# A change to a kernel

A Trainium2 kernel in Tile. Each change is traced through the code before it is run; then its result is given, and at the end why.

## The inputs

From the reference program:

~~~python
D_MODEL = 2048
BATCH = 1
SEQ = 512
DEPTH = 1
CHUNK = 64
LEFT_CHUNKS = 8
BAND = LEFT_CHUNKS + 1
D_MIX = D_MODEL
D_ATTN = D_MIX // 2
D_CONV = D_MIX - D_ATTN
HEAD_DIM = 64
N_HEADS = D_ATTN // HEAD_DIM
REL_CLIP = 256
N_REL = 2 * REL_CLIP + 1
CONV_WIDTH = 3
D_IN_PROJ = 3 * D_ATTN + 3 * D_CONV
N_GROUPS = 4
EXPERTS_PER_GROUP = 8
N_EXPERTS = N_GROUPS * EXPERTS_PER_GROUP
TOP_K_INNER = 2
D_EXPERT = 512
MOE_BLOCK = 128
EPS = 1e-6
NEG_INF = -1e30
kernel_name = "hymba_chunk_attn_shortconv_hiermoe"
_drawn_inputs = setup_inputs
def setup_inputs(seed: int = 0) -> dict:
    key = jax.random.key(seed)
    ks = jax.random.split(key, 18)
    f32 = jnp.float32
    nrm = lambda k, shape, sc: (jax.random.normal(k, shape, f32) * sc).astype(f32)
    return {
        "x": nrm(ks[0], (BATCH, SEQ, D_MODEL), 1.0),
        "norm1": 1.0 + nrm(ks[1], (DEPTH, D_MODEL), 0.02),
        "w_in": nrm(ks[2], (DEPTH, D_MODEL, D_IN_PROJ), D_MODEL ** -0.5),
        "rel_bias": nrm(ks[3], (DEPTH, N_HEADS, N_REL), 0.1),
        "conv_w": nrm(ks[4], (DEPTH, CONV_WIDTH, D_CONV), CONV_WIDTH ** -0.5),
        "g_out_attn": 1.0 + nrm(ks[5], (DEPTH, D_ATTN), 0.02),
        "g_out_conv": 1.0 + nrm(ks[6], (DEPTH, D_CONV), 0.02),
        "w_out": nrm(ks[7], (DEPTH, D_MIX, D_MODEL), D_MIX ** -0.5),
        "norm2": 1.0 + nrm(ks[8], (DEPTH, D_MODEL), 0.02),
        "w_router_group": nrm(ks[9], (DEPTH, D_MODEL, N_GROUPS), D_MODEL ** -0.5),
        "b_router_group": nrm(ks[10], (DEPTH, N_GROUPS), 0.01),
        "w_router_expert": nrm(ks[11], (DEPTH, D_MODEL, N_EXPERTS), D_MODEL ** -0.5),
        "b_router_expert": nrm(ks[12], (DEPTH, N_EXPERTS), 0.01),
        "w_gate": nrm(ks[13], (DEPTH, N_EXPERTS, D_MODEL, D_EXPERT), D_MODEL ** -0.5),
        "w_up": nrm(ks[14], (DEPTH, N_EXPERTS, D_MODEL, D_EXPERT), D_MODEL ** -0.5),
        "w_down": nrm(ks[15], (DEPTH, N_EXPERTS, D_EXPERT, D_MODEL), D_EXPERT ** -0.5),
        "norm_final": 1.0 + nrm(ks[16], (D_MODEL,), 0.02),
    }
def setup_inputs(seed=0):
    import zlib
    import numpy as np
    out = dict(_drawn_inputs(seed))
    spreads = {}
    factors = {'g_out_attn': 2.93,
     'g_out_conv': 3.88,
     'norm2': 2.875,
     'b_router_group': 6.654,
     'b_router_expert': 7.548,
     'norm_final': 2.907}
    for name, (base, spread) in spreads.items():
        noise = np.random.default_rng([zlib.crc32(name.encode()), seed]).standard_normal(out[name].shape)
        drawn = base * np.exp(spread * noise) if base else spread * noise
        out[name] = __import__('jax').numpy.asarray(drawn.astype(out[name].dtype))
    for name, factor in factors.items():
        out[name] = (out[name] * factor).astype(out[name].dtype)
    return out
~~~

## The kernel

This version passes the check below. Parts that the changes do not touch are left out, as marked.

~~~python
from contextlib import ExitStack
import numpy as np
import concourse.bass as bass
import concourse.tile as tile
from concourse import mybir
from concourse._compat import with_exitstack
from concourse.masks import make_identity
F32 = mybir.dt.float32
F32R = mybir.dt.float32r
BF = mybir.dt.bfloat16
I32 = mybir.dt.int32
AF = mybir.ActivationFunctionType
ALU = mybir.AluOpType
AX = mybir.AxisListType
PSUM = bass.MemoryType.PSUM
P = 128
S = 512
D = 2048
KT = D // P
NT = S // P
H = 16
DH = 64
NE = 32
NG = 4
# ... lines 25 to 38 stand in the diff
    _OFF[_k] = (_n, _n + _w)
    _n += _w
NSM = _n
@with_exitstack
def tile_hymba_moe_layer(ctx, tc, xr, xT, smalls, wr, b3, wv, wt, wo, wgu, wd, out):
    nc = tc.nc
    def pool(stack, name, bufs=1, space=None, side="left"):
        kw = dict(name=name, bufs=bufs, reuse_waits="tile", side=side)
        if space is not None:
            kw["space"] = space
        return stack.enter_context(tc.tile_pool(**kw))
    cs = pool(ctx, "cs")
    sm = cs.tile([P, NSM], F32, name="sm")
    def smc(k):
        a, b = _OFF[k]
        return sm[:, a:b]
    ident = cs.tile([P, P], F32, name="ident")
# ... lines 56 to 64 left out
    rs2 = cs.tile([P, NT], F32, name="rs2")
    def rsqrt(dst, src, scale, w):
        nc.vector.tensor_scalar(dst, src, scale, EPS, ALU.mult, ALU.add)
        nc.gpsimd.tensor_tensor(dst, dst, mhalf[:, 0:w], ALU.pow)
    p3p = pool(ctx, "p3p")
# ... lines 70 to 110 left out
    nc.vector.tensor_scalar(esel, smc("eidx"), smc("ecol"), None, ALU.is_equal)
# ... lines 112 to 118 left out
    for _ in range(3):
# ... lines 120 to 129 left out
    def load_first():
        raw = wrp.tile([P, 4, S], F32, name="raw", tag="raw", bufs=2)
        ws = []
        for k, n in ((0, 1), (1, 1), (2, 2)):
            nc.sync.dma_start(xTr[:, k:k + n, :], xT[:, k:k + n, :])
            nc.sync.dma_start(raw[:, k:k + n, :], wv[0, 0, :, k:k + n, :])
            if k % 2 == 0:
                ws.append([whp.tile([P, 2, S], F32R, name=m, tag=m, bufs=3) for m in ("whi", "wlo")])
# ... lines 138 to 157 left out
        for _ in range(min(n, len(fill))):
# ... lines 159 to 161 left out
    def proj_v(b):
        ps = [pp.tile([P, S], F32, name="pp", tag="pp") for _ in range(NT)]
        for c in range(4):
# ... lines 165 to 171 left out
            for hf in range(2):
                w = ws[hf] if first else split_w(raw[:, 2 * hf:2 * hf + 2, :], [P, 2, S])
                for j in range(2):
                    kt = 4 * c + 2 * hf + j
# ... lines 176 to 183 left out
    def proj_t(hb, nfill=None):
        ps = [pp.tile([P, S], F32, name="pp", tag="pp") for _ in range(2)]
        raws = [load_w(wt[hb, c], [P, 8, 256]) for c in range(2)]
        ws = [split_w(raws[0][:, 0:4, :], [P, 4, 256])]
        for s4 in range(4):
# ... lines 189 to 192 left out
            for j in range(4):
                kt = 4 * s4 + j
# ... lines 195 to 243 left out
    def attention(g, L1, R1, R2):
        seq = []
        for c in range(2):
# ... lines 247 to 252 left out
            for i in range(NT):
                for par in range(2):
                    box = []
# ... lines 256 to 266 left out
    for g in range(4):
        L1, R1, R2 = [], [], []
        ps = proj_t(g, FR)
# ... lines 270 to 279 left out
        ps = proj_t(4 + g, FR)
        drain_fill()
        for c in range(2):
            tmp = ap.tile([P, S], F32, name="tmp", tag="tmp", bufs=2)
            nc.vector.tensor_tensor(tmp, ps[c], rstdB, ALU.mult)
            for par in range(2):
                lo, hi = 64 * par, 64 * par + 64
                r1 = ap.tile([P, S], F32R, name="R1", tag="R1", bufs=4)
                r2 = ap.tile([P, S], F32R, name="R2", tag="R2", bufs=4)
# ... lines 289 to 303 left out
    for hb in range(4):
        us, ys = [], []
        ps = proj_t(8 + hb, FR)
# ... lines 307 to 310 left out
        ps = proj_t(12 + hb, FR)
# ... lines 312 to 323 left out
        ps = proj_t(16 + hb)
        if hb == 3:
# ... lines 326 to 328 left out
            mixAs = ExitStack()
            map_ = pool(mixAs, "map", side="right")
            mC, mA = [None] * 4, [None] * 4
# ... lines 332 to 349 left out
    X = xp.tile([P, NT, D], F32, name="X")
    bt = pool(ctx, "bt")
# ... lines 352 to 358 left out
    psR = pool(psB, "psR", bufs=1, space=PSUM, side="right")
# ... lines 360 to 363 left out
        sps = psR.tile([P, 2 * NT], F32, name="tr", tag="tr")
# ... lines 365 to 373 left out
    eye2 = bt.tile([P, 64], F32, name="eye2")
    nc.vector.tensor_tensor(eye2, ident[:, 0:64], ident[:, 64:P], ALU.add)
    def out_half(db, k, m, tail=None):
        ps = [psP.tile([P, S], F32, name="po", tag="po") for _ in range(NT)]
        raws = [load_w(wo[db, 2 * k + c], [P, 4, S]) for c in range(2)]
        ws = [split_w(raws[0][:, 0:2, :], [P, 2, S])]
        def prods(t, ct):
            for n, (a, bb) in enumerate(PASS):
                nc.tensor.matmul(ps[t], m[ct // 2][a][:, ct % 2, P * t:P * t + P], ws[ct // 2][bb][:, ct % 2, :],
                                 start=ct == 0 and n == 0, stop=ct == 7 and n == 2)
        def add(t):
            xs = X[:, t, S * db:S * db + S]
            nc.vector.scalar_tensor_tensor(xs, ps[t], sac[:, 4 * k + t:4 * k + t + 1], xs, ALU.mult, ALU.add)
        for s2 in range(4):
            if s2 < 3:
                o = 2 * ((s2 + 1) % 2)
                ws.append(split_w(raws[(s2 + 1) // 2][:, o:o + 2, :], [P, 2, S]))
            if tail is None or s2 < 2:
                for ct in (2 * s2, 2 * s2 + 1):
                    for t in range(NT):
                        prods(t, ct)
            if db == 0 and k == 0 and s2 == 0:
                norms()
                load_b()
        for t in range(NT):
            if tail is not None:
                prods(t, 4)
                prods(t, 5)
                tail(t, 0)
                prods(t, 6)
# ... lines 404 to 428 stand in the diff
        chunks.setdefault(e, []).extend(load_e(wgu[e, c] if c < 8 else wd[e, c - 8]) for c in cs)
# ... lines 430 to 442 stand in the diff
                tr = psR.tile([P, S], F32, name="tr", tag="tr")
                for t in range(NT):
                    nc.tensor.transpose(tr[:, P * t:P * t + P], X[:, t, P * (kt + q):P * (kt + q) + P], ident)
                xt2.append(bt.tile([P, S], F32, name="x1T", tag="x1T", bufs=2))
                nc.scalar.copy(xt2[q], tr)
# ... lines 448 to 459 stand in the diff
    lps = psR.tile([P, NT, 64], F32, name="lps", tag="tr")
    lg = rp.tile([P, NT, 36], F32, name="lg")
    OHk = [rp.tile([P, NT, NE], BF, name=f"o{k}") for k in range(2)]
    mm = [rp.tile([P, NT], F32, name=f"m{k}") for k in range(3)]
    OH = rp.tile([P, NT, NE], BF, name="OH")
# ... lines 465 to 470 stand in the diff
        for q in range(4):
            nc.tensor.transpose(tr[:, q, :], X[:, t, P * (12 + q):P * (13 + q)], ident)
        xts[t] = bt.tile([P, 4, P], F32, name="x1T", tag="x1T", bufs=2)
        nc.vector.tensor_copy(xts[t][:, 0:2, :], tr[:, 0:2, :])
        nc.scalar.copy(xts[t][:, 2:4, :], tr[:, 2:4, :])
    def first_max(m, src, n):
        o = rp.tile([P, n], F32, name="o", tag=f"o{n}", bufs=2)
        v = rp.tile([P, 1], F32, name="v", tag="v", bufs=4)
        nc.vector.tensor_reduce(m, src, AX.X, ALU.max)
        nc.vector.scalar_tensor_tensor(o, src, m, smc("desc")[:, NE - n:NE], ALU.is_equal, ALU.mult)
        nc.vector.tensor_reduce(v, o, AX.X, ALU.max)
        return o, v
    def route(t):
# ... lines 484 to 487 left out
        nc.vector.scalar_tensor_tensor(l, lps[:, t, 0:36], rs2[:, t:t + 1], smc("rb"), ALU.mult, ALU.add)
        o, v = first_max(mm[0][:, t:t + 1], l[:, 0:4], 4)
        nc.vector.tensor_scalar(o, o, v, OUT, ALU.is_lt, ALU.mult)
        em = rp.tile([P, 2, NE], F32, name="em", tag="em", bufs=2)
        nc.vector.tensor_tensor(em[:, 0, :].rearrange("p (g e) -> p g e", g=4),
                                l[:, 4:36].rearrange("p (g e) -> p g e", g=4),
                                o.unsqueeze(2).to_broadcast([P, 4, 8]), ALU.add)
        o1, o2 = OHk[0][:, t, :], OHk[1][:, t, :]
        o, v = first_max(mm[1][:, t:t + 1], em[:, 0, :], NE)
        nc.vector.tensor_scalar(o1, o, v, None, ALU.is_equal)
        nc.vector.scalar_tensor_tensor(em[:, 1, :], o1, OUT, em[:, 0, :], ALU.mult, ALU.add)
        o, v = first_max(mm[2][:, t:t + 1], em[:, 1, :], NE)
        nc.vector.tensor_scalar(o2, o, v, None, ALU.is_equal)
        nc.vector.tensor_tensor(OH[:, t, :], o1, o2, ALU.add)
# ... lines 502 to 504 left out
    with tc.manual_schedule(engines={mybir.EngineType.PE}):
        out_half(3, 1, mC, tail)
        x1_rows(NT - 1)
        route(NT - 1)
    mixCs.close()
    dense.close()
    er1 = pool(ctx, "er1", side="right")
    er2 = pool(ctx, "er2", side="right")
    ylp = pool(ctx, "ylp")
    wk = pool(ctx, "wk")
    prefetch(1, 4, 5)
    for c, pl, tag, n in ((6, ylp, "Yl", 1), (7, wk, "xg", 2)):
        w = pl.tile([P, D], F32, name="w", tag=tag, bufs=n)
# ... lines 518 to 524 stand in the diff
    psX = pool(ctx, "psX", space=PSUM)
    def rt(shape, name, dt=F32, keep=False):
        return (wk if keep else rtp).tile(shape, dt, name=name)
    iota1 = smc("iota1")
    g2b = smc("g2")
    def select(blocks, col):
        n = sum(w for w, _, _ in blocks)
        Sm = wk.tile([P, NT, n], F32, name="Sm", tag="Sm", bufs=2)
        for w, o, c in blocks:
            nc.vector.tensor_tensor(Sm[:, :, o:o + w], iota1[:, 0:w].unsqueeze(1).to_broadcast([P, NT, w]),
                                    col(c).to_broadcast([P, NT, w]), ALU.is_equal)
        return Sm
    rkp = psL.tile([P, NT, NE], F32, name="rkp", tag="lg")
    RW = rt([P, NT, 2, NE], "RW", keep=True)
    RK, wtok = RW[:, :, 0, :], RW[:, :, 1, :]
    Sm = wk.tile([P, NT, 2 * SLOT], F32, name="Sm", tag="Sm", bufs=2)
    xg = wk.tile([P, KT, 2 * SLOT], F32, name="xg", tag="xg", bufs=2)
    def first_gather(pss, k0, t):
        for i, ps in enumerate(pss):
            for q in range(4):
                kt = k0 + 4 * i + q
                nc.tensor.matmul(ps[:, q, :], X[:, t, P * kt:P * kt + P], Sm[:, t, :],
                                 start=t == 0 and q == 0, stop=t == NT - 1 and q == 3)
            if t == NT - 1:
                kt = k0 + 4 * i
                nc.vector.tensor_tensor(xg[:, kt:kt + 4, :], ps,
                                        g2b[:, kt:kt + 4].unsqueeze(2).to_broadcast([P, 4, P]), ALU.mult)
    with tc.manual_schedule(engines={mybir.EngineType.PE}):
        xps = [psX.tile([P, 4, P], F32, name="xps", tag="gx", bufs=3) for _ in range(2)]
        def rank(t):
# ... lines 555 to 557 left out
            nc.vector.scalar_tensor_tensor(RK[:, t, :], rkp[:, t, :], 1.0, OH[:, t, :], ALU.add, ALU.mult)
            return nc.vector.tensor_tensor(Sm[:, t, :].rearrange("p (e s) -> p e s", e=2),
                                    iota1.unsqueeze(1).to_broadcast([P, 2, SLOT]),
                                    RK[:, t, 0:2].unsqueeze(2).to_broadcast([P, 2, SLOT]), ALU.is_equal)
        rank(0)
        rank(1)
        first_gather(xps, 0, 0)
        rank(2)
        first_gather(xps, 0, 1)
        first_gather(xps[0:1], 0, 2)
# ... lines 568 to 587 stand in the diff
            todo.pop(0)()
    def gate_up(xg, blocks, ch, fill, pre=None):
        pss = [psX.tile([P, S], F32, name="gu", tag="gx", bufs=3) for _ in blocks]
        for c in range(8):
            w = ch[c].rearrange("p (j g f) -> p j g f", j=2, g=2)
            if pre is not None:
                pre(c)
            for (n, o, _), ps in zip(blocks, pss):
                for j in range(2):
                    for g in range(2):
                        r = 64 * g if n == SLOT else 64 * j + 32 * g
                        q = 2 * c + j if n == SLOT else c
                        nc.tensor.matmul(ps[r:r + n, :], xg[:, 2 * c + j, o:o + n], w[:, j, g, :],
                                         start=q == 0, stop=q == (KT - 1 if n == SLOT else 7))
            run(fill if isinstance(fill, int) else fill[c])
        return pss
    def act1(n, ps, rcol):
        sg = bt.tile([n, S], F32, name="sg", tag="junk", bufs=1)
        if n == SLOT:
            a = bt.tile([SLOT, S], F32, name="a", tag="r1", bufs=1)
            nc.scalar.activation(sg, ps[0:64, :], AF.Silu, scale=rcol[0:64])
            nc.vector.scalar_tensor_tensor(a, ps[64:128, :], rcol[64:128], sg, ALU.mult, ALU.mult)
            return a
        g2 = bt.tile([SLOT, S], F32, name="g2t", tag="x1T", bufs=2)
        a = g2[0:32, :]
        nc.scalar.copy(g2, ps[64:128, :])
        nc.vector.tensor_tensor(sg, ps[0:32, :], g2[0:32, :], ALU.add)
        nc.scalar.activation(sg, sg, AF.Silu, scale=rcol[0:32])
        nc.vector.tensor_tensor(a, ps[32:64, :], g2[32:64, :], ALU.add)
        nc.vector.scalar_tensor_tensor(a, a, rcol[0:32], sg, ALU.mult, ALU.mult)
        return a
    def act2(n, a):
        tp = psM.tile([P, 4, n], F32, name="mp", tag="cb", bufs=3)
        for f in range(4):
            nc.tensor.transpose(tp[:, f, :], a[:, P * f:P * f + P], ident[0:n, 0:n])
        aT = wk.tile([P, 4, n], F32, name="aT", tag="aT", bufs=2)
        nc.scalar.copy(aT, tp)
        return aT
    def down(parts, ch, Yh, Yl, mid):
        ws = [ch[8 + db].rearrange("p (f c) -> p f c", f=4) for db in range(4)]
        def block(n, r0, aT, wc, db):
            k = P // n
            ps = psX.tile([P, 256], F32, name="dn", tag="dn", bufs=2)
# ... lines 631 to 635 left out
            for q in range(k):
                c0 = 512 * db + 256 * q
                src, wq = ps[n * q:n * q + n, :], wc[n * q:n * q + n]
                nc.scalar.activation(Yh[r0:r0 + n, c0:c0 + 256], src, AF.Copy, scale=wq)
                nc.vector.scalar_tensor_tensor(Yl[r0:r0 + n, c0:c0 + 256], src, wq,
                                               Yh[r0:r0 + n, c0:c0 + 256].bitcast(F32), ALU.mult, ALU.subtract)
        for db in range(4):
            if db == 2:
                run(mid)
            for p in parts:
                if p[0] == SLOT or db % 2:
                    block(*p, db if p[0] == SLOT else db - 1)
    def slot_t(Sm, w):
        tp = psM.tile([w, S], F32, name="mp", tag="cb", bufs=3)
        for t in range(NT):
            nc.tensor.transpose(tp[:, P * t:P * t + P], Sm[:, t, :], ident)
# ... lines 652 to 673 stand in the diff
    xe = rt([P, NE], "xe", keep=True)
    xtot = rt([P, 1], "xtot", keep=True)
    ctl = rt([1, NE + 1], "ctl", I32, keep=True)
# ... lines 677 to 685 stand in the diff
        for t in range(NT):
            nc.tensor.matmul(cntp, onesb, OH[:, t, :], start=t == 0, stop=t == NT - 1)
        cnt, key, cmp = (rt([P, NE], n) for n in ("cnt", "key", "cmp"))
        keyc, rankc = rt([P, 1], "keyc"), rt([P, 1], "rankc")
        cntc = rt([P, 1], "cntc")
        nc.vector.tensor_copy(cnt, cntp)
        nc.vector.scalar_tensor_tensor(key, cnt, 32.0, smc("rev"), ALU.mult, ALU.add)
        nc.vector.tensor_tensor(cmp, key, esel, ALU.mult)
# ... lines 694 to 700 stand in the diff
        nc.vector.tensor_reduce(cntc, cnt, AX.X, ALU.add)
        return cntc
    def by_tokens():
        tp = psR.tile([64, S], F32, name="rwt", tag="tr")
        for t in range(NT):
            nc.tensor.transpose(tp[:, P * t:P * t + P], RW[:, t, :, :].rearrange("p k e -> p (k e)"), ident)
        T = rt([64, S], "RWT")
        nc.scalar.copy(T, tp)
        return T
    def by_place(cntc, T):
        pl = psL.tile([P, NT + 1, 2, NE], F32, name="pl", tag="lg")
# ... lines 712 to 718 stand in the diff
        nc.vector.tensor_copy(npos, pl[:, NT, 1, :])
    def weights():
        gs = rt([P, NT], "gs")
        gd = rt([P, NT, 4], "gd")
        w1 = rt([P, NT], "w1")
        w2 = rt([P, NT], "w2")
        nc.vector.tensor_tensor(gd, lg[:, :, 0:4], mm[0].unsqueeze(2).to_broadcast([P, NT, 4]), ALU.subtract)
        nc.scalar.activation(gd, gd, AF.Exp)
        nc.vector.tensor_reduce(gs, gd, AX.X, ALU.add)
        nc.vector.tensor_tensor(w2, mm[2], mm[1], ALU.subtract)
        nc.scalar.activation(w2, w2, AF.Exp)
        nc.vector.scalar_tensor_tensor(w1, w2, 1.0, gs, ALU.add, ALU.mult)
        nc.vector.reciprocal(w1, w1)
# ... lines 732 to 762 stand in the diff
    def first(c):
        if c in (2, 4):
            ps = psX.tile([P, 4, P], F32, name="xps", tag="gx", bufs=3)
            for t in range(NT):
                first_gather([ps], 4 * c // 2 + 4, t)
        if c == 1:
            box["cntc"] = counts()
            box["rhs"] = weights()
        if c == 3:
            box["T"] = by_tokens()
        if c == 4:
            by_place(box["cntc"], box["T"])
        if c == 5:
            box["WT"] = slots(box["rhs"])
        if c == 7:
            slots_by_place(box["WT"])
    with tc.manual_schedule(engines={mybir.EngineType.PE}), tc.issue_after(sel_end.ins):
        ps_first, = gate_up(xg, [(SLOT, 0, 0)], chunks[0], 0, first)
    rstack.close()
    psB.close()
    psM = pool(ctx, "psM", space=PSUM, side="right")
    yhp = pool(ctx, "yhp")
    def sq3(ap2, a):
        return ap2.rearrange("p (a b) -> p a b", a=a)
    def pick(dst, m, row, sc, a):
        nc.vector.tensor_tensor(sc, m, row.unsqueeze(1).to_broadcast([P, a, NE]), ALU.mult)
        nc.vector.tensor_reduce(dst, sc, AX.X, ALU.add)
    def order():
        for k in range(4):
            nc.vector.tensor_copy(W32[32 * k:32 * k + 32, 0:NE - LIGHT], WRv[0:32, 0, LIGHT:NE])
        for j, h in enumerate(HEAVY):
# ... lines 794 to 799 stand in the diff
                                smc("thr").unsqueeze(1).to_broadcast([P, NE, 8]), ALU.is_gt)
# ... lines 801 to 808 stand in the diff
        rm = bt.tile([P, NT, 2, SLOT], F32, name="rm", tag="r1", bufs=1)
# ... lines 810 to 816 stand in the diff
    def ytile():
        Yh = yhp.tile([P, D], F32R, name="Yh", tag="Yh", bufs=1)
        Yl = ylp.tile([P, D], F32R, name="Yl", tag="Yl", bufs=1)
        return Yh, Yl
    def overflow_tables():
        nonlocal ovt
        ovt = bt.tile([P, 4, NT * NOV], F32, name="ovt", tag="ovt", bufs=1)
        RKo, Wo = (sq3(ovt[:, k, :], NT) for k in range(2))
        ta = yhp.tile([P, D], F32, name="ta", tag="Yh", bufs=1)
        tb = ylp.tile([P, D], F32, name="tb", tag="Yl", bufs=1)
        cmp = sq3(ta[:, 0:1024], NE)
        EO, df = sq3(ta[:, 1024:1536], NOV), sq3(ta[:, 1536:2048], NOV)
        ge, mo = sq3(tb[:, 0:512], NOV), sq3(tb[:, 512:1024], NOV)
        st, ob, eo = tb[:, 1024:1056], tb[:, 1056:1072], tb[:, 1072:1088]
        nc.vector.tensor_tensor(cmp, eidx.unsqueeze(1).to_broadcast([P, NE, NE]),
                                eidx.unsqueeze(2).to_broadcast([P, NE, NE]), ALU.is_lt)
        pick(st, cmp, xe, cmp, NE)
        oi = eidx[:, 0:NOV].unsqueeze(2).to_broadcast([P, NOV, NE])
        nc.vector.tensor_tensor(df, oi, st.unsqueeze(1).to_broadcast([P, NOV, NE]), ALU.subtract)
        nc.vector.tensor_tensor(EO, df, xe.unsqueeze(1).to_broadcast([P, NOV, NE]), ALU.is_lt)
        nc.vector.tensor_scalar(ge, df, 0.0, None, ALU.is_ge)
        nc.vector.tensor_tensor(EO, EO, ge, ALU.mult)
        nc.vector.scalar_tensor_tensor(df, df, float(SLOT), cap.unsqueeze(1).to_broadcast([P, NOV, NE]),
                                       ALU.mult, ALU.add)
        nc.vector.tensor_tensor(df, df, EO, ALU.mult)
        nc.vector.tensor_reduce(ob, df, AX.X, ALU.add)
        pick(eo, EO, perm, df, NOV)
        nc.vector.tensor_copy(ovi, eo[0:1, :])
        for t in range(NT):
            pick(RKo[:, t, :], EO, RWv[:, t, 0, :], mo, NOV)
            nc.vector.tensor_tensor(RKo[:, t, :], RKo[:, t, :], ob, ALU.subtract)
            pick(Wo[:, t, :], EO, RWv[:, t, 1, :], mo, NOV)
# ... lines 849 to 870 stand in the diff
            nc.vector.tensor_copy(arr[:, :, 0:NOV - 1], tmp[:, :, 0:NOV - 1])
        tmpi = wk.tile([1, NOV], I32, name="shi", tag="shi", bufs=1)
        nc.vector.tensor_copy(tmpi[:, 0:NOV - 1], ovi[:, 1:NOV])
        nc.vector.tensor_copy(ovi[:, 0:NOV - 1], tmpi[:, 0:NOV - 1])
    def overflow():
        nblk = nc.values_load(ctl[0:1, NE:NE + 1], min_val=0, max_val=NOV - 1,
                              skip_runtime_bounds_check_because="1024 picks fill at most 15 further blocks of 64")
        with tc.If(nblk > 0):
            overflow_tables()
            with tc.For_i(0, nblk):
                overflow_block()
            for t in range(NT):
                for db in range(4):
                    sumsq_f(t, db)
    def full(c, o):
        return c, [(SLOT, o, c)]
    def half(c, o):
        return c, [(32, o, c)]
    mids = [i for i in range(2, LIGHT) if i not in HEAVY]
# ... lines 890 to 896 stand in the diff
        return [[0, 1], [2, 3]] if len(unit) == 4 else [[i] for i in range(len(unit))]
    loads = [(u[i][0], c) for u in units for g in groups(u) for cs in (range(8), range(8, 12)) for i in g for c in cs]
    loads = loads[:6] + loads[8:]
    regs = {}
    used = [0]
    def pump(n):
# ... lines 903 to 909 stand in the diff
                e = slice(pos, pos + 1)
            else:
                if pos not in regs:
                    regs[pos] = nc.sync.value_load(ctl[0:1, pos:pos + 1], min_val=0, max_val=NE - 1)
                e = bass.ds(regs[pos], 1)
            src = wgu[e, c] if c < 8 else wd[e, c - 8]
            chunks.setdefault(pos, []).append(load_e(src.rearrange("o p f -> (o p) f")))
    nfb = None
    ssf = rt([P, NT, 4], "ssf", keep=True)
    rsf = rt([P, NT], "rsf", keep=True)
    prev = []
    def sumsq_f(t, db, src=None):
        jnk = bt.tile([P, S], F32, name="jnk", tag="junk", bufs=1)
        nc.scalar.activation(jnk, ACC[:, t, S * db:S * db + S] if src is None else src, AF.Square, accum_out=ssf[:, t, db:db + 1])
    def rcol(c):
        return WRv[:, 1, c:c + 1]
    def wcol(n, c):
        return WRv[:, 0, c:c + 1] if n == SLOT else W32[:, c - LIGHT:c - LIGHT + 1]
    def rkcol(c):
# ... lines 929 to 937 stand in the diff
        Sm, xg, gu_ = cur
        cur = None
# ... lines 940 to 958 stand in the diff
            acts = []
            for i in turn:
                e, blocks = units[p][i]
                if p == 0 and i == 0:
                    pss = [ps_first]
                    order()
                    cur = rows(1)
                else:
                    pss = gate_up(xg, blocks, chunks[e], plan[i][0], pre)
                pump(8 if p or i else 6)
                acts.append([act1(n, ps, rcol(c)) for (n, _, c), ps in zip(blocks, pss)])
            for i, act in zip(turn, acts):
# ... lines 971 to 985 stand in the diff
        run(len(todo))
# ... lines 987 to 993 stand in the diff
                for r in (0, SLOT):
                    nc.tensor.matmul(tp[r:r + SLOT, P * t:P * t + P], Sm[:, t, SLOT * i:SLOT * i + SLOT], ident,
                                     start=True, stop=True)
            ST = bt.tile([P, S], F32R, name="ST", tag="x1T", bufs=2)
            nc.vector.tensor_copy(ST, tp)
            return ST
        def down1(db, aT, wc, ch, Y):
            w = ch[8 + db].rearrange("p (f c) -> p f c", f=4)
            ps = psX.tile([P, 256], F32, name="dn", tag="dn", bufs=2)
# ... lines 1003 to 1006 left out
            for hh in range(2):
                sl = slice(512 * db + 256 * hh, 512 * db + 256 * hh + 256)
                src, wh = ps[64 * hh:64 * hh + 64, :], wc[64 * hh:64 * hh + 64]
                nc.scalar.activation(Y[0:64, sl], src, AF.Copy, scale=wh)
                nc.vector.scalar_tensor_tensor(Y[64:128, sl], src, wh, Y[0:64, sl].bitcast(F32),
                                               ALU.mult, ALU.subtract)
        def comb1(ST, Y, t, db):
            sl = slice(S * db, S * db + S)
            cb = psM.tile([P, S], F32, name="cb", tag="cb", bufs=3)
            nc.tensor.matmul(cb, ST[:, P * t:P * t + P], Y[:, sl], start=True, stop=True)
            nc.vector.tensor_tensor(ACC[:, t, sl], ACC[:, t, sl], cb, ALU.add)
        def gain(q):
            tp = psM.tile([P, S], F32, name="mp", tag="cb", bufs=3)
            for k in range(4):
                nc.tensor.transpose(tp[:, P * k:P * k + P], smc("nf")[:, 4 * q + k:4 * q + k + 1].to_broadcast([P, P]),
                                    ident)
# ... lines 1023 to 1028 left out
        for i, (c, blocks) in enumerate(units[p]):
# ... lines 1030 to 1036 left out
            if i == 0:
                ST = slot_t2(i)
# ... lines 1039 to 1048 left out
        ST = STs[0]
        for db in range(4):
# ... lines 1051 to 1055 left out
        for t, ps in enumerate(ends):
# ... lines 1057 to 1062 left out
    cur = (Sm, xg, [])
    for p in range(len(units)):
        if cur is None:
            cur = rows(p)
        if p == len(units) - 1:
            nfb = wk.tile([P, D], F32, name="nfb", tag="xg", bufs=2)
        with tc.manual_schedule(engines={mybir.EngineType.PE}):
            step(p) if p < len(units) - 1 else last_step(p)
    overflow()
    for t in range(NT):
        nc.vector.tensor_reduce(rsf[:, t:t + 1], ssf[:, t, :], AX.X, ALU.add)
        rsqrt(rsf[:, t:t + 1], rsf[:, t:t + 1], 1.0 / D, 1)
        for db in range(4):
            sl = slice(S * db, S * db + S)
            nc.vector.scalar_tensor_tensor(ACC[:, t, sl], ACC[:, t, sl], rsf[:, t:t + 1],
                                           nfb[:, sl], ALU.mult, ALU.mult)
            nc.sync.dma_start(out[:, t, sl], ACC[:, t, sl])
def _layout(inputs):
    f = np.float32
    g = {k: np.asarray(v) for k, v in inputs.items()}
    x = g["x"][0]
    A = {}
    A["xr"] = x.reshape(NT, P, D).transpose(1, 0, 2)
    A["xT"] = x.T.reshape(KT, P, S).transpose(1, 0, 2)
    def col(v):
        return v.reshape(-1, P).T
    rb = np.concatenate([g["b_router_group"][0], g["b_router_expert"][0]])
    cst = {
        "g1": col(g["norm1"][0]),
        "gout": np.concatenate([col(g["g_out_attn"][0]), col(g["g_out_conv"][0])], axis=1),
        "g2": col(g["norm2"][0]),
        "nf": col(g["norm_final"]),
        "cw": g["conv_w"][0].reshape(3, 8, P).transpose(2, 1, 0).reshape(P, 24),
        "rb": np.broadcast_to(rb, (P, 36)),
# ... lines 1097 to 1102 stand in the diff
                                        np.where(np.arange(32) >= LIGHT, 32, 64)).astype(f), (P, 32)),
        "thr": np.broadcast_to(np.arange(0, 512, 64, dtype=f), (P, 8)),
    }
    A["smalls"] = np.concatenate([cst[k] for k, _ in _COLS], axis=1)
    wr = np.concatenate([g["w_router_group"][0], g["w_router_expert"][0], np.zeros((D, 28), f)], axis=1)
    A["wr"] = wr.reshape(KT, P, 64).transpose(1, 0, 2)
    dist = 384 + np.arange(P)[:, None] - np.arange(S)[None, :]
    idx = np.clip(dist, -256, 256) + 256
    idx = np.where((np.arange(P)[:, None] < 64) & (np.arange(S)[None, :] >= 448), 513, idx)
    rel = np.concatenate([g["rel_bias"][0], np.full((H, 1), NEG, f)], axis=1)
    A["b3"] = rel[:, idx].reshape(8, 2, P, S).transpose(0, 2, 1, 3)
    w = g["w_in"][0]
    A["wv"] = w[:, 2048:3072].reshape(4, 4, P, 2, S).transpose(3, 0, 2, 1, 4)
    wt = np.concatenate([w[:, 0:1024], w[:, 1024:2048], w[:, 5120:6144], w[:, 4096:5120], w[:, 3072:4096]], axis=1)
    A["wt"] = wt.reshape(2, 8, P, 20, 256).transpose(3, 0, 2, 1, 4)
    A["wo"] = g["w_out"][0].reshape(4, 4, P, 4, S).transpose(3, 0, 2, 1, 4)
    gu = np.stack([g["w_gate"][0], g["w_up"][0]], axis=2)
    A["wgu"] = gu.reshape(NE, 8, 2, P, 2, 512).transpose(0, 1, 3, 2, 4, 5).reshape(NE, 8, P, 2048)
    A["wd"] = g["w_down"][0].reshape(NE, 4, P, 4, S).transpose(0, 3, 2, 1, 4).reshape(NE, 4, P, D)
    return {k: np.ascontiguousarray(v, dtype=v.dtype) for k, v in A.items()}
_INS = ["xr", "xT", "smalls", "wr", "b3", "wv", "wt", "wo", "wgu", "wd"]
def kernel(**inputs):
# ... lines 1125 to 1130 left out
    for name in _INS:
        a = A[name]
        arrays[f"in_{name}_dram"] = a
        args.append(nc.dram_tensor(f"in_{name}_dram", a.shape, mybir.dt.from_np(a.dtype), kind="ExternalInput").ap())
    args.append(nc.dram_tensor("out_0_dram", (P, NT, D), F32, kind="ExternalOutput").ap())
# ... lines 1136 to 1140 left out
~~~

## The check

Each version is built for the chip and then run in the instruction-level simulator with its race detector on. The run must end, and the outputs must be finite and agree with the reference within bounds. A version can fail by a data race, a semaphore race, a deadlock, NaN or inf, wrong values, a read of memory that it has not written, or a refusal by the build. The simulator fills memory that was never written with NaN and refuses most reads of bytes that still belong to an earlier tile. Tile gives a tile its slot at its first write; tiles of one tag take their slots in the order in which the code first writes them, while other ready work may be reordered; a deadlock over slots is found when the kernel is built. The race detector takes semaphore waits and drains, with what follows from them, as order. Queue order serves between TensorE's matmuls and transposes, except in the row-tile case below; on another engine it does not order a compute instruction's write after an earlier compute instruction's read, whatever the distance. It also counts as data races, when nothing orders them, two engines on one PSUM bank and 32-partition quadrant, reads included; two matmuls from different row tiles of one tiling mode into one bank and quadrant; and two Pool instructions in which different Q7 cores both read or both write the same 16 partitions, the cores being counted from each operand's start partition. A wait on an engine's compute instruction covers its earlier compute instructions. Most reads of SBUF or PSUM bytes last written under another tensor's name are refused, padding included.

## Change 1, to the kernel above

~~~diff
--- before.py
+++ after.py
@@ -25,14 +25,14 @@
 EG = 8
 SLOT = 64
 NOV = 16
-RING = 11
+RING = 14
 HEAVY = (2, 3)
 LIGHT = 22
 EPS = 1e-6
 NEG = -1e30
 OUT = -1e30
 _COLS = [("g1", 16), ("gout", 16), ("g2", 16), ("nf", 16), ("cw", 24), ("rb", 36),
-         ("iota1", 64), ("desc", 32), ("ecol", 1), ("eidx", 32), ("thr", 8), ("rev", 32), ("cap", 32)]
+         ("iota1", 64), ("desc", 32), ("ecol", 1), ("tok", 4), ("eidx", 32), ("thr", 8), ("rev", 32), ("cap", 32)]
 _OFF = {}
 _n = 0
 for _k, _w in _COLS:
@@ -404,25 +404,21 @@
                 prods(t, 7)
                 tail(t, 1)
             add(t)
-    er1 = er2 = ACC = None
+    er1 = er2 = R2 = None
     nload = [0]
     chunks = {}
     def load_e(src):
         n = nload[0]
         nload[0] += 1
-        if n < 25:
-            k = n % 15
-        else:
-            k = (n - 25) % RING
-            k = 10 + k if k < 5 else k - 5
+        k = n % RING
         if k < 6:
             t = P3[:, 2048 * k:2048 * k + 2048]
         elif k < 10:
-            t = ACC[:, k - 6, :]
+            t = R2[:, k - 6, :]
         elif k < 12:
             t = er1.tile([P, 2048], F32, name="ew1", tag="ew1", bufs=2)
         else:
-            t = er2.tile([P, 2048], F32, name="ew2", tag="ew2", bufs=3)
+            t = er2.tile([P, 2048], F32, name="ew2", tag="ew2", bufs=2)
         nc.sync.dma_start(t, src)
         return t
     def prefetch(e, *cs):
@@ -430,13 +426,24 @@
     def sumsq(db, t):
         junk = bt.tile([P, S], F32, name="junk", tag="junk", bufs=1)
         nc.scalar.activation(junk, X[:, t, S * db:S * db + S], AF.Square, accum_out=ssq2[:, t, db:db + 1])
-    for db in range(3):
+    dp = pool(ctx, "dp", space=bass.MemoryType.DRAM)
+    xd = dp.tile([S, D], F32, name="xd")
+    def keep_rows(t, c0, c1):
+        nc.gpsimd.dma_start(xd[P * t:P * t + P, c0:c1], X[:, t, c0:c1])
+    for db in range(4):
         out_half(db, 0, mA)
         if db == 0:
             mixed.close()
+        if 0 < db < 3:
+            prefetch(0, *range(3 * db - 3, 3 * db))
+    mixAs.close()
+    accp = pool(ctx, "accp")
+    R2 = accp.tile([P, NT, D], F32, name="R2")
+    for db in range(3):
         out_half(db, 1, mC)
         for t in range(NT):
             sumsq(db, t)
+            keep_rows(t, S * db, S * db + S)
         for kt in range(4 * db, 4 * db + 4, 2):
             xt2 = []
             for q in range(2):
@@ -448,12 +455,8 @@
             for q in range(2):
                 nc.tensor.matmul(lgp[64 * q:64 * q + 64, :], wrr[:, kt + q, :], xt2[q], start=kt == 0, stop=kt == 10)
         if db < 2:
-            prefetch(0, *range(3 * db, 3 * db + 3))
-    out_half(3, 0, mA)
-    mixAs.close()
-    accp = pool(ctx, "accp")
-    ACC = accp.tile([P, NT, D], F32, name="ACC")
-    prefetch(1, 0, 1, 2, 3)
+            prefetch(1, 2 * db, 2 * db + 1)
+    ACC = X
     rp = pool(ctx, "rp")
     lgT = bt.tile([P, S], F32, name="lgT", tag="r1", bufs=1)
     nc.scalar.copy(lgT, lgp)
@@ -465,6 +468,7 @@
     xts = {}
     def x1_rows(t):
         sumsq(3, t)
+        keep_rows(t, 3 * S, D)
         nc.vector.tensor_reduce(rs2[:, t:t + 1], ssq2[:, t, :], AX.X, ALU.add)
         rsqrt(rs2[:, t:t + 1], rs2[:, t:t + 1], 1.0 / D, 1)
         tr = psP.tile([P, 4, P], F32, name="tr3", tag="po")
@@ -518,7 +522,6 @@
         nc.sync.dma_start(w, wgu[0, c])
         chunks[0].insert(c, w)
     prefetch(1, 6, 7)
-    prefetch(0, 8)
     rstack = ExitStack()
     rtp = pool(rstack, "rtp")
     psPs.close()
@@ -568,20 +571,18 @@
         sel_end = rank(3)
         first_gather(xps[1:2], 4, 2)
         first_gather(xps, 0, 3)
-    def gather_units(Sm, w):
+    def gather_units(idx, w):
+        xr_ = wk.tile([w, D], F32, name="xr_", tag="xr_", bufs=1)
+        nc.gpsimd.indirect_dma_start(out=xr_, out_offset=None, in_=xd[:, :],
+                                     in_offset=bass.IndirectOffsetOnAxis(ap=idx, axis=0))
         xg = wk.tile([P, KT, w], F32, name="xg", tag="xg", bufs=2)
-        box = []
-        def unit(kt):
-            if kt % 4 == 0:
-                box.append(psX.tile([P, 4, w], F32, name="xps", tag="gx", bufs=3))
-            ps = box[-1]
-            for t in range(NT):
-                nc.tensor.matmul(ps[:, kt % 4, :], X[:, t, P * kt:P * kt + P], Sm[:, t, :],
-                                 start=t == 0, stop=t == NT - 1)
-            if kt % 4 == 3:
-                nc.vector.tensor_tensor(xg[:, kt - 3:kt + 1, :], ps,
-                                        g2b[:, kt - 3:kt + 1].unsqueeze(2).to_broadcast([P, 4, w]), ALU.mult)
-        return xg, [lambda kt=kt: unit(kt) for kt in range(KT)]
+        def unit(k):
+            ps = psX.tile([P, 4, w], F32, name="xps", tag="gx", bufs=3)
+            for q in range(4):
+                nc.tensor.transpose(ps[:, q, :], xr_[:, P * (k + q):P * (k + q) + P], ident[0:w, 0:w])
+            nc.vector.tensor_tensor(xg[:, k:k + 4, :], ps,
+                                    g2b[:, k:k + 4].unsqueeze(2).to_broadcast([P, 4, w]), ALU.mult)
+        return xg, [lambda k=k: unit(k) for k in range(0, KT, 4)]
     todo = []
     def run(n):
         for _ in range(min(n, len(todo))):
@@ -652,22 +653,22 @@
         ST = bt.tile([w, S], F32R, name="ST", tag="x1T", bufs=2)
         nc.vector.tensor_copy(ST, tp)
         return ST
-    def comb(ST, Yh, Yl, w, t, db, base):
+    def comb(ST, Yh, Yl, w, t, db):
         sl = slice(S * db, S * db + S)
         cb = psM.tile([P, S], F32, name="cb", tag="cb", bufs=3)
         nc.tensor.matmul(cb, ST[:, P * t:P * t + P], Yh[0:w, sl], start=True, stop=False)
         nc.tensor.matmul(cb, ST[:, P * t:P * t + P], Yl[0:w, sl], start=False, stop=True)
-        nc.vector.tensor_tensor(ACC[:, t, sl], base[:, t, sl], cb, ALU.add)
-    def comb_units(Sm, Yh, Yl, w, base):
+        nc.vector.tensor_tensor(ACC[:, t, sl], ACC[:, t, sl], cb, ALU.add)
+    def comb_units(Sm, Yh, Yl, w):
         box = []
         us = [lambda: box.append(slot_t(Sm, w))]
         for db in range(4):
             for t in range(NT):
-                us.append(lambda t=t, db=db: comb(box[0], Yh, Yl, w, t, db, base))
+                us.append(lambda t=t, db=db: comb(box[0], Yh, Yl, w, t, db))
         return us
-    eidx, cap = smc("eidx"), smc("cap")
+    eidx, cap, tok = smc("eidx"), smc("cap"), smc("tok")
     NV = NE + len(HEAVY)
-    MT = rt([64, 2, NE], "MT")
+    MT = rt([96, 3, NE], "MT")
     nc.gpsimd.memset(MT, 0.0)
     perm = rt([P, NE], "perm", keep=True)
     npos = rt([P, NE], "npos", keep=True)
@@ -677,9 +678,10 @@
     ovi = rt([1, NOV], "ovi", I32, keep=True)
     RWv = rt([P, NT, 2, NE], "RWv", keep=True)
     RKh = rt([P, NT, len(HEAVY)], "RKh", keep=True)
-    WRv = rt([P, 2, NV], "WRv", keep=True)
+    WRv = rt([P, 3, NV], "WRv", keep=True)
+    idx = rt([P, 16], "idx", I32, keep=True)
     W32 = rt([P, NV - LIGHT], "W32", keep=True)
-    Wh = rt([P, NT, len(HEAVY), 2], "Wh", keep=True)
+    Wh = rt([P, NT, len(HEAVY), 3], "Wh", keep=True)
     ovt = None
     def counts():
         cntp = psL.tile([P, NE], F32, name="cntp", tag="lg")
@@ -694,7 +696,7 @@
         nc.vector.tensor_reduce(keyc, cmp, AX.X, ALU.add)
         nc.vector.tensor_scalar(cmp, key, keyc, None, ALU.is_gt)
         nc.vector.tensor_reduce(rankc, cmp, AX.X, ALU.add)
-        for k in range(2):
+        for k in range(3):
             q = slice(NE * k, NE * k + NE)
             nc.vector.tensor_scalar(MT[q, k, :], eidx[q], rankc[q], None, ALU.is_equal)
         nc.vector.tensor_tensor(cnt, cnt, esel, ALU.mult)
@@ -712,7 +714,7 @@
         for k, col in enumerate((smc("ecol"), cntc)):
             nc.tensor.matmul(pl[:, NT, k, :], col[0:NE].to_broadcast([NE, P]), MT[0:NE, 0, :], start=True, stop=True)
         for t in range(NT):
-            nc.tensor.matmul(pl[:, t, :, :], T[:, P * t:P * t + P], MT, start=True, stop=True)
+            nc.tensor.matmul(pl[:, t, :, :], T[:, P * t:P * t + P], MT[0:64, 0:2, :], start=True, stop=True)
         nc.vector.tensor_copy(ctl[:, 0:NE], pl[0:1, NT, 0, :])
         nc.vector.tensor_copy(RWv, pl[:, 0:NT])
         nc.vector.tensor_copy(perm, pl[:, NT, 0, :])
@@ -732,31 +734,32 @@
         nc.vector.tensor_tensor(w2, w2, w1, ALU.mult)
         rhs = []
         for k, wgt in enumerate((w1, w2)):
-            r = rt([P, NT, 2, NE], f"rhs{k}")
+            r = rt([P, NT, 3, NE], f"rhs{k}")
             nc.vector.tensor_tensor(r[:, :, 0, :], OHk[k], wgt.unsqueeze(2).to_broadcast([P, NT, NE]), ALU.mult)
             nc.vector.tensor_tensor(r[:, :, 1, :], OHk[k], rs2.unsqueeze(2).to_broadcast([P, NT, NE]), ALU.mult)
+            nc.vector.tensor_tensor(r[:, :, 2, :], OHk[k], tok.unsqueeze(2).to_broadcast([P, NT, NE]), ALU.mult)
             rhs.append(r)
         nc.vector.tensor_tensor(wtok, rhs[0][:, :, 0, :], rhs[1][:, :, 0, :], ALU.add)
         return rhs
     def slots(rhs):
-        wt_ = psR.tile([64, P], F32, name="wt", tag="tr")
+        wt_ = psR.tile([96, P], F32, name="wt", tag="tr")
         for k in range(2):
             tmp = rtp.tile([P, NT, NE], F32, name="tmp", tag="tmp", bufs=1)
             rr = rt([P, NT], f"rr{k}")
             nc.vector.tensor_tensor(tmp, OHk[k], RK, ALU.mult)
             nc.vector.tensor_reduce(rr, tmp, AX.X, ALU.add)
-            rm = rtp.tile([P, NT, 2, SLOT], F32, name="rm", tag="rm", bufs=1)
+            rm = bt.tile([P, NT, 2, SLOT], F32, name="rm", tag="r1", bufs=1)
             for d in range(2):
                 nc.vector.tensor_tensor(rm[:, :, d, :], iota1.unsqueeze(1).to_broadcast([P, NT, SLOT]),
                                         rr.unsqueeze(2).to_broadcast([P, NT, SLOT]), ALU.is_equal)
             for t in range(NT):
                 nc.tensor.matmul(wt_, rhs[k][:, t, :, :], rm[:, t, :, :],
                                  start=k == 0 and t == 0, stop=k == 1 and t == NT - 1)
-        WT = rt([64, P], "WT")
+        WT = rt([96, P], "WT")
         nc.scalar.copy(WT, wt_)
         return WT
     def slots_by_place(WT):
-        wp = psR.tile([P, 2, NE], F32, name="wp", tag="tr")
+        wp = psR.tile([P, 3, NE], F32, name="wp", tag="tr")
         nc.tensor.matmul(wp, WT, MT, start=True, stop=True)
         nc.vector.tensor_copy(WRv[:, :, 0:NE], wp)
     box = {}
@@ -794,6 +797,12 @@
             nc.vector.tensor_scalar(RKh[:, :, j:j + 1], RWv[:, :, 0, h:h + 1], -float(SLOT), None, ALU.add)
             nc.vector.tensor_copy(Wh[:, :, j, 0:1], RWv[:, :, 1, h:h + 1])
             nc.vector.tensor_copy(Wh[:, :, j, 1:2], rs2.unsqueeze(2))
+            nc.vector.tensor_copy(Wh[:, :, j, 2:3], tok.unsqueeze(2))
+        for u, unit in enumerate(units):
+            for _, blocks in unit if u else ():
+                for n, o, c in blocks:
+                    if c < NE:
+                        set_idx(u, n, o, c)
         ta = ylp.tile([P, NE, 8], F32, name="ta", tag="Yl", bufs=1)
         nc.vector.tensor_tensor(npos, npos, cap, ALU.subtract)
         nc.vector.tensor_tensor(ta, npos.unsqueeze(2).to_broadcast([P, NE, 8]),
@@ -801,8 +810,12 @@
         nc.vector.tensor_reduce(xe, ta, AX.X, ALU.add)
         nc.vector.tensor_reduce(xtot, xe, AX.X, ALU.add)
         nc.vector.tensor_copy(ctl[:, NE:NE + 1], xtot[0:1, :])
+    def set_idx(u, n, o, c):
+        r = o if n == SLOT else 64 * (o // 64)
+        nc.vector.tensor_copy(idx[o:o + n, u:u + 1], WRv[r:r + n, 2, c:c + 1])
     def order_heavy(j):
         slot_values(WRv[:, :, NE + j], RKh[:, :, j:j + 1], Wh[:, :, j, :])
+        set_idx(units.index(Hv[j]), 32, SLOT, NE + j)
         for k in range(4):
             nc.vector.tensor_copy(W32[32 * k:32 * k + 32, NE - LIGHT + j:NE - LIGHT + j + 1], WRv[0:32, 0, NE + j:NE + j + 1])
     def slot_values(dst, rkcol, vals):
@@ -810,7 +823,7 @@
         for d in range(2):
             nc.vector.tensor_tensor(rm[:, :, d, :], iota1.unsqueeze(1).to_broadcast([P, NT, SLOT]),
                                     rkcol.to_broadcast([P, NT, SLOT]), ALU.is_equal)
-        lp = psM.tile([P, 2], F32, name="mp", tag="cb", bufs=3)
+        lp = psM.tile([P, 3], F32, name="mp", tag="cb", bufs=3)
         for t in range(NT):
             nc.tensor.matmul(lp, rm[:, t, :, :], vals[:, t, :], start=t == 0, stop=t == NT - 1)
         nc.vector.tensor_copy(dst, lp)
@@ -849,22 +862,24 @@
     def overflow_block():
         e = nc.sync.value_load(ovi[0:1, 0:1], min_val=0, max_val=NE - 1)
         RKo, Wo, tmp = (sq3(ovt[:, k, :], NT) for k in range(3))
-        rhs_o = sq3(ovt[:, 3, 0:2 * NT], NT)
+        rhs_o = sq3(ovt[:, 3, 0:3 * NT], NT)
         So = select([(SLOT, 0, 0)], lambda c: RKo[:, :, 0:1])
-        xo, us = gather_units(So, SLOT)
+        nc.vector.tensor_copy(rhs_o[:, :, 0:1], Wo[:, :, 0:1])
+        nc.vector.tensor_copy(rhs_o[:, :, 1:2], rs2.unsqueeze(2))
+        nc.vector.tensor_copy(rhs_o[:, :, 2:3], tok.unsqueeze(2))
+        wro = wk.tile([P, 3], F32, name="wro", tag="wro", bufs=1)
+        slot_values(wro, RKo[:, :, 0:1], rhs_o)
+        nc.vector.tensor_copy(idx[0:SLOT, 0:1], wro[0:SLOT, 2:3])
+        xo, us = gather_units(idx[0:SLOT, 0:1], SLOT)
         for u in us:
             u()
-        nc.vector.tensor_copy(rhs_o[:, :, 0:1], Wo[:, :, 0:1])
-        nc.vector.tensor_copy(rhs_o[:, :, 1:2], rs2.unsqueeze(2))
-        wro = wk.tile([P, 2], F32, name="wro", tag="wro", bufs=1)
-        slot_values(wro, RKo[:, :, 0:1], rhs_o)
         ch = [load_e(wgu[bass.ds(e, 1), c].rearrange("o p f -> (o p) f")) for c in range(8)]
         ps, = gate_up(xo, [(SLOT, 0, 0)], ch, 0)
         ch += [load_e(wd[bass.ds(e, 1), c].rearrange("o p f -> (o p) f")) for c in range(4)]
         aT = act2(SLOT, act1(SLOT, ps, wro[:, 1:2]))
         Yh, Yl = ytile()
         down([(SLOT, 0, aT, wro[:, 0:1])], ch, Yh, Yl, 0)
-        for u in comb_units(So, Yh, Yl, SLOT, ACC):
+        for u in comb_units(So, Yh, Yl, SLOT):
             u()
         for arr in (RKo, Wo):
             nc.vector.tensor_copy(tmp[:, :, 0:NOV - 1], arr[:, :, 1:NOV])
@@ -890,7 +905,7 @@
     N = [[full(mids[i], 0), full(mids[i + 1], SLOT)] for i in range(0, len(mids), 2)]
     Hv = [[(h, [(SLOT, 0, h), (32, SLOT, NE + j)]), half(LIGHT + j, 96)] for j, h in enumerate(HEAVY)]
     Q = [[half(c + k, 32 * k) for k in range(4)] for c in range(LIGHT + len(HEAVY), NE, 4)]
-    units = [[full(0, 0), full(1, SLOT)], Q[0], Hv[0], Hv[1]] + N[:-2] + [Q[1]] + N[-2:]
+    units = [[full(0, 0), full(1, SLOT)], Q[0], N[0], Hv[0], Hv[1]] + N[1:-2] + [Q[1]] + N[-2:]
     def groups(unit):
         if unit is units[0]:
             return [[0, 1]]
@@ -903,7 +918,7 @@
         used[0] += n
         while nload[0] < len(loads):
             m = nload[0]
-            if used[0] < m + 1 - (15 if m < 36 else RING):
+            if used[0] < m + 1 - RING:
                 break
             pos, c = loads[m]
             if pos < 2:
@@ -929,9 +944,9 @@
         return RWv[:, :, 0, c:c + 1] if c < NE else RKh[:, :, c - NE:c - NE + 1]
     def rows(p):
         Sm = select([b for _, bl in units[p] for b in bl], rkcol)
-        return (Sm,) + gather_units(Sm, P)
+        return (Sm,) + gather_units(idx[:, p:p + 1], P)
     def gather_to(g, n):
-        while len(g) > KT - n:
+        while len(g) > 4 - n:
             g.pop(0)()
     def step(p):
         nonlocal cur, prev
@@ -940,19 +955,19 @@
         todo.extend(prev)
         if p:
             cur = rows(p + 1)
-            todo.extend([lambda g=cur[2], n=n: gather_to(g, n + 1) for n in range(KT)])
+            todo.extend([lambda g=cur[2], n=n: gather_to(g, n + 1) for n in range(4)])
         if p == 1:
             for j in range(len(HEAVY)):
                 todo.insert(-4 * j - 2, lambda j=j: order_heavy(j))
         Yh, Yl = ytile()
         def pre(c):
-            gather_to(gu_, min(KT, 2 * (c + c % 2) + 4))
+            gather_to(gu_, min(4, (c + c % 2) // 2 + 1))
         if p == 0:
             plan = [(0, 0, 0, 0)] * 2
         elif len(units[p]) == 4:
             plan = [(1, 0, 0, 0), (1, 3, 0, 0), (1, 2, 1, 0), (1, 2, 1, 0)]
         else:
-            plan = [((2, 2, 2, 2, 2, 2, 1, 1), 4, 1, 1), (1, 2, 1, 1)]
+            plan = [(1, 2, 1, 1), (1, 2, 1, 1)]
         turns = groups(units[p])
         left = len(units[p])
         for turn in turns:
@@ -971,15 +986,15 @@
                 e, blocks = units[p][i]
                 _, gap, aft, mid = plan[i]
                 left -= 1
-                if p == 0:
-                    gather_to(cur[2], 4 * i + 2)
+                if p == 0 and i:
+                    gather_to(cur[2], 4)
                 if left == 0:
                     gap = max(gap, len(todo) - aft - mid)
                 run(gap)
                 aTs = [act2(n, a) for (n, _, _), a in zip(blocks, act)]
                 run(aft)
                 if left == 0:
-                    prev = comb_units(Sm, Yh, Yl, 2 * SLOT, ACC if p else X)
+                    prev = comb_units(Sm, Yh, Yl, 2 * SLOT)
                     prev.pop(0)()
                 down([(n, o, aT, wcol(n, c)) for (n, o, c), aT in zip(blocks, aTs)], chunks[e], Yh, Yl, mid)
                 pump(4)
@@ -987,7 +1002,7 @@
     def last_step(p):
         Sm, xg, gu_ = cur
         todo.extend(prev)
-        gather_to(gu_, KT)
+        gather_to(gu_, 4)
         def slot_t2(i):
             tp = psM.tile([P, S], F32, name="mp", tag="cb", bufs=3)
             for t in range(NT):
@@ -1097,6 +1112,7 @@
         "iota1": np.broadcast_to(np.arange(1, 65, dtype=f), (P, 64)),
         "desc": np.broadcast_to(np.arange(32, 0, -1, dtype=f), (P, 32)),
         "ecol": np.arange(P, dtype=f).reshape(P, 1) % 32,
+        "tok": (np.arange(P).reshape(P, 1) + P * np.arange(NT)).astype(f),
         "eidx": np.broadcast_to(np.arange(32, dtype=f), (P, 32)),
         "rev": np.broadcast_to(np.concatenate([[4e5, 2e5], np.arange(29, -1, -1)]).astype(f), (P, 32)),
         "cap": np.broadcast_to(np.where(np.isin(np.arange(32), HEAVY), 96,
~~~

### Trace

1. Hunks in order.
   - `RING` goes 11→14, and a "tok" column (4) is added.
   - `load_e` uses `k = n % RING`, `R2` replaces ACC in slots 6–9, and `ew2` drops to bufs=2.
   - A DRAM tile `xd` is added, written by `keep_rows` (Pool DMA).
   - The k=0 halves now run for all four db first. `mixAs` closes earlier, `R2` is allocated, and prefetches move.
   - `ACC = X`, `x1_rows` gains `keep_rows`, and `prefetch(0, 8)` goes.
   - `gather_units` becomes an indirect DMA into `xr_` (wk, bufs=1) plus PE transposes into tag gx.
   - `comb` loses `base`.
   - MT, WRv, Wh, rhs, WT, wp and lp widen from 2 to 3, and `idx` [P,16] I32 is added.
   - `slots`' `rm` moves to bt tag "r1".
   - `set_idx` is added, and `order`, `order_heavy` and `overflow_block` change.
   - Units are reordered, and the counts in `pump`, `gather_to`, `pre` and `plan` change.
   - "tok" data is added in `_layout`.

2. Ring. Loads after `loads[:6] + loads[8:]` are (0,0–5) at m=0–5, (1,0–7) at 6–13, (0,8–11) at 14–17, (1,8–11) at 18–21. Prefetches: db=1 gives `range(0,3)`, db=2 gives `range(3,6)`, so n=0–5 in P3. `prefetch(1, 2*db, 2*db+1)` for db 0,1 gives n=6–9 in R2, after R2 exists. `prefetch(1,4,5)` gives n=10,11 in ew1, and `prefetch(1,6,7)` gives n=12,13 in ew2. nload=14, so `loads[14]`=(0,8) comes next, as the removed prefetch requires.

3. Does pump reuse a slot before its readers are written? `used < m+1-14`: the first `pump(6)` lets m=14–19 go, into slots 0–5, whose readers (the first gate_up) stand earlier. `pump(8)` lets m=20–27 go, slots 6–13, read by expert 1's gate_up, already emitted. ew1 and ew2 each take two consecutive n per cycle, matching bufs=2. Closed.

4. X as accumulator. `out_half(db,1)` finishes x1 for columns of db 0–2, then `keep_rows(t, S*db, S*db+S)` follows; `x1_rows` stores `3*S..D` beside `sumsq(3,t)`, which needs the same finished rows. All four column blocks of all four row blocks reach `xd`. Is X still needed raw after a comb writes it? `first_gather` reads X before any comb is emitted, and later gathers read `xd`. Tile derives the write-after-read waits on X, the DMA reads included. mA is last read by the fourth k=0 half, before `mixAs.close()`. The name `R2` was a list in the attention loop; `attention` takes it as a parameter, so its deferred work keeps its own binding.

5. idx coverage. mids are 4–21, giving 9 N units. units count 1+1+1+2+6+1+2=14, within 16 columns. In `order()`, for Q: o=0,32 read WRv rows 0–31, and o=64,96 read rows 64–95. `rm[:, :, d, :]` for d=0,1 duplicates the 64 slots on partitions 64–127, so these are slots 0–31. N: rows 0–63 and 64–127. Hv: rows 0–63 and 96–127 from `order`, and rows 64–95 from `order_heavy` with o=64. The single-input copies start on partitions 0, 32, 64 or 96.

6. Is idx for Hv written before its gather? `order_heavy` runs within step 1; `rows(3)` (Hv[0]) is called in step 2 and Hv[1] in step 3. This is what moving N[0] ahead provides. `rows(1)` follows `order()` in step 0, and `rows(2)` is full from `order()`.

7. Index values. rhs row 2 is `OHk*tok`, with MT block 64–95 selecting k=2; `wp[p,2,place]` is one token number, at most 511, exact in fp32. Empty slots give 0, a legal row; their Sm columns are zero and their weights zero. wt_ has M=96 and K for wp is 96; MT is memset whole first, and `by_place` uses `MT[0:64, 0:2, :]` against T's 64 rows. Heavy: `RKh` is −64 for tokens outside the expert, so the unmasked tok in Wh is not picked.

8. xr_ with bufs=1. Could the DMA for p+1 wait on transposes that PE issues after those of p+1? Step 0 pops all four with `gather_to(cur[2], 4)` at i=1. Step p≥1 places four `gather_to` entries in todo, and `run(gap)` with left==0 plus aft and mid, then `run(len(todo))`, drain it. So gu_ is empty when the next rows is called, and the old xr_ is releasable. Transposes map [w,128] to [128,w] with `ident[0:w,0:w]`; four of w=128 fill one 2 KiB bank, in gx as before.

9. Tag "x1T" in step 1. todo is 16 combs then g0–g3. `insert(-2)` puts oh0 before g2; `insert(-6)` on the resulting list puts oh1 before the last comb. Two gate_ups run 16 entries, so the last comb is left. x1T then holds ST, still needed, and g2 of act 0; act 1 wants a third of bufs=2. Is that a deadlock? PE next issues act 0's transposes, since plan[0] has gap 0 and needs neither act 1 nor the comb. That frees act 0's slot, act 1 takes it, and `run(3)` then issues the comb. Step 0 waits the same way on "r1". The circle does not form.

10. Tag "r1". order_heavy's rm comes in step 1, where n=32 acts use x1T, not r1. Step 0's a tiles were transposed earlier. `slots`' rm precedes every act1, after lgT. In later two-expert steps todo is 20 and the plan drains 8+2+1+1, then 8; ST is finished by the second act.

11. Space. ew2 gives back 8192 bytes per partition, and xr_ takes 8192. rtp loses rm (2048) and gains 1024 for rhs and 128 for MT. Permanent additions are 16 (sm), 64 (idx), 136 (WRv), 16 (Wh) and padding, some hundreds of bytes. The total cannot be formed; growth is small.

12. Overflow. `rhs_o` uses 12 of 64 columns; lp is [P,3], wro is [P,3], and idx column 0 is no unit's column; wro is filled before the copy into `idx[0:SLOT, 0:1]`. The indirect load is from Pool, where the Trainium skill puts indirect DMA, and `xd` is DRAM.

13. Weighing. No step ends in a fault. The riskiest new access is the indirect read of `xd` through `idx`; it is closed by `set_idx` covering all 128 rows before each `rows(p)`, and by `keep_rows` filling every column. What remains is space that cannot be summed and the tight x1T pass of step 9. The forecast is that the version passes.

Verdict before the run: it passes the check (chance of passing: 77 in 100).

### Result

The version deadlocked.

~~~text
DeadlockException: Deadlock detected!
Tile xr__7384 (needed by I-7387, InstDMACopy from kernel.py::576) is waiting for a slot of tag 'xr_' (without tag= or offset=, a tile's tag is its name) of pool 'wk' (bufs=1); all of that tag's slots are held by xr__7037.
Tile Sm_7380 (needed by I-7381, InstTensorTensor from kernel.py::537) is waiting for a slot of tag 'Sm' (without tag= or offset=, a tile's tag is its name) of pool 'wk' (bufs=2); all of that tag's slots are held by Sm_6409, Sm_7033.
Tile Yh_7042 (needed by I-7149, InstActivation from kernel.py::640) is waiting for a slot of tag 'Yh' (without tag= or offset=, a tile's tag is its name) of pool 'yhp' (bufs=1); all of that tag's slots are held by Yh_6417.
Tile dn_7170 (needed by I-7171, InstMatmult from kernel.py::634) is waiting for a slot of tag 'dn' (without tag= or offset=, a tile's tag is its name) of pool 'psX' (bufs=2); all of that tag's slots are held by dn_7140, dn_7153.
Tile ew1_7207 (needed by I-7208, InstDMACopy from kernel.py::422) is waiting for a slot of tag 'ew1' (without tag= or offset=, a tile's tag is its name) of pool 'er1' (bufs=2); all of that tag's slots are held by ew1_7013, ew1_7015.
If the tiles on a line above must be live at the same time, raise bufs= for their tag or give some of them another tag.
  line 1152, in kernel: with _tile.TileContext(nc) as tc:
~~~

## Trying a fix

`Yh` has one slot, so `Yh_7042` needs every comb reading `Yh_6417` to have run. `dn_7140` and `dn_7153` await evacuation into `Yh_7042`; PE, in program order under `manual_schedule`, stands at `dn_7170`, the db 2 tile of `down`. The new `plan` line set this off. In a two-expert step, `todo` holds 16 combs, then 4 gathers. Before the first `down`, it runs 8 + 2 + 1 = 11 entries, and `mid` runs one more before `dn_7170`. Four combs stand behind that tile and never issue. The old line ran 14 + 4 + 1 = 19. The `xr_`, `Sm` and `ew1` lines follow from the stopped PE. A repair can issue all 16 combs before the first `down`. Fills of 14 and a gap of 2 do so. The four-expert plan delays only one comb in step 1, and `run(3)` issues it before a third `dn` tile.

~~~diff
--- before.py
+++ after.py
@@ -968,5 +968,5 @@
             plan = [(1, 0, 0, 0), (1, 3, 0, 0), (1, 2, 1, 0), (1, 2, 1, 0)]
         else:
-            plan = [(1, 2, 1, 1), (1, 2, 1, 1)]
+            plan = [((2, 2, 2, 2, 2, 2, 1, 1), 2, 1, 1), (1, 2, 1, 1)]
         turns = groups(units[p])
         left = len(units[p])
~~~

The first expert now runs 14 entries in `gate_up` and 2 in the gap, so all 16 combs precede its `down` and `Yh` is released. One gather follows in aft and one in mid; the second `gate_up` runs the other two, so `xr_` is free for the next `rows`. Space is unchanged. The main risk is a fault in later steps, the overflow block or the indirect reads that the deadlock hid. Chance of passing: 76 in 100.

The patched version passed the check.

The pass confirms that too few combs ran before the first `down`. It does not test the fills and the gap apart, and the patched version was not run on a chip. The patch cures the order itself. It gives up the even fill of one unit per chunk in the first expert's `gate_up`; that plan would have put 12 combs in the first expert's part and 4 in the second's. By the code's counts, a gap of 8 with the fill left at 1 would also issue 16 combs first.

## Why change 1 failed

The deciding rule is in the code and in the message. A tag with `bufs=1` gives its next tile a slot only after the last reader of the old tile, and PE keeps the written order under `manual_schedule`. A reader that PE holds behind work which waits for that slot closes a circle. Before the change, the larger fills and gap of the two-expert plan put every comb ahead of `act2`, so no such reader was left.

On a chip. The build stops while the instructions are being ordered, so no program exists and nothing reaches a chip.

The trace in hindsight. Step 10 had the numbers: "the plan drains 8+2+1+1, then 8". It put them only to tags r1 and x1T and never asked which combs remain when `down` first writes `Yh`. Its "then 8" is never reached. No step visited tag "Yh" or "dn". The line to read was `nc.scalar.activation(Yh[r0:r0 + n, c0:c0 + 256], src, AF.Copy, scale=wq)`.

Step 8's claim that the old `xr_` is releasable also assumed that the step completes.

Step 9's circle in step 1 does not form, but its reason is incomplete. The `Yh` evacuations of expert 0 wait for the comb that is left there. PE gets through only because a half block writes `dn` at odd `db`, two tiles for two slots, before `run(3)`. The patched version keeps that path.

Step 11 miscounts one addition: `Wh` grows by 4 × 2 × 1 fp32 values, 32 bytes per partition and not 16. That has no part in the failure.

To carry over. When a change alters how many deferred units run between hand-ordered PE work, count those still pending at the first write of each new tile whose tag has all its slots held by tiles they read; with bufs=1 one such tile is enough. Then count how many PSUM tiles PE can fill before it blocks ahead of them.
